# A change to a kernel

A Trainium2 kernel in raw Bass. Each change is traced through the code before it is run; then its result is given, and at the end why.

## The inputs

From the reference program:

~~~python
D_MODEL = 1024
BATCH = 1
SEQ = 512
DEPTH = 2
N_EVEN = (DEPTH + 1) // 2
N_ODD = DEPTH // 2
A_HEADS = 8
A_HEAD_DIM = 64
IDX_HEADS = 4
IDX_DIM = 64
TOPK_MAX = 256
Q_BLOCK = 128
B_HEADS = 4
B_DK = 64
B_DV = 128
GLA_RANK = 16
GLA_TAU = 16.0
GLA_CHUNK = 64
C_WIDTH = D_MODEL
CONV_WIDTH = 31
REL_BUCKETS = 32
REL_MAX_EXACT = 16
REL_MAX_DIST = 128
EPS = 1e-6
A_W = A_HEADS * A_HEAD_DIM
B_KW = B_HEADS * B_DK
B_VW = B_HEADS * B_DV
EVEN_SPLIT = [A_W, A_W, A_W, A_W,
              IDX_HEADS * IDX_DIM, IDX_DIM, IDX_HEADS,
              B_KW, B_KW, B_VW, B_VW, GLA_RANK]
EVEN_COLS = int(sum(EVEN_SPLIT))
ODD_SPLIT = [C_WIDTH, C_WIDTH, C_WIDTH]
ODD_COLS = int(sum(ODD_SPLIT))
MIX_W = A_W + B_VW
kernel_name = "hybrid_dsa_gla_conformer_block"
_drawn_inputs = setup_inputs
def setup_inputs(seed: int = 0) -> dict:
    key = jax.random.key(seed)
    ks = jax.random.split(key, 20)
    f32 = jnp.float32
    nrm = lambda k, shape, s: jax.random.normal(k, shape, f32) * s
    return {
        "x": nrm(ks[0], (BATCH, SEQ, D_MODEL), 1.0),
        "rel_bias": nrm(ks[1], (REL_BUCKETS, A_HEADS), 0.5),
        "norm_even": 1.0 + nrm(ks[2], (N_EVEN, D_MODEL), 0.02),
        "w_in_even": nrm(ks[3], (N_EVEN, D_MODEL, EVEN_COLS), D_MODEL ** -0.5),
        "w_gla_lr": nrm(ks[4], (N_EVEN, GLA_RANK, B_KW), GLA_RANK ** -0.5),
        "b_gla_lr": nrm(ks[5], (N_EVEN, B_KW), 0.1),
        "gla_norm": 1.0 + nrm(ks[6], (N_EVEN, B_DV), 0.02),
        "w_out_even": nrm(ks[7], (N_EVEN, MIX_W, D_MODEL), MIX_W ** -0.5),
        "norm_odd": 1.0 + nrm(ks[8], (N_ODD, D_MODEL), 0.02),
        "w_in_odd": nrm(ks[9], (N_ODD, D_MODEL, ODD_COLS), D_MODEL ** -0.5),
        "conv_w": nrm(ks[10], (N_ODD, CONV_WIDTH, C_WIDTH), CONV_WIDTH ** -0.5),
        "conv_b": nrm(ks[11], (N_ODD, C_WIDTH), 0.02),
        "conv_ln_g": 1.0 + nrm(ks[12], (N_ODD, C_WIDTH), 0.02),
        "conv_ln_b": nrm(ks[13], (N_ODD, C_WIDTH), 0.02),
        "w_out_odd": nrm(ks[14], (N_ODD, C_WIDTH, D_MODEL), C_WIDTH ** -0.5),
        "norm_f": 1.0 + nrm(ks[15], (D_MODEL,), 0.02),
    }
def setup_inputs(seed=0):
    import zlib
    import numpy as np
    out = dict(_drawn_inputs(seed))
    spreads = {}
    factors = {'norm_even': 2.949,
     'b_gla_lr': 2.97,
     'gla_norm': 6.568,
     'norm_odd': 6.336,
     'conv_b': 4.409,
     'conv_ln_g': 7.643,
     'conv_ln_b': 8.0,
     'norm_f': 2.864}
    for name, (base, spread) in spreads.items():
        noise = np.random.default_rng([zlib.crc32(name.encode()), seed]).standard_normal(out[name].shape)
        drawn = base * np.exp(spread * noise) if base else spread * noise
        out[name] = __import__('jax').numpy.asarray(drawn.astype(out[name].dtype))
    for name, factor in factors.items():
        out[name] = (out[name] * factor).astype(out[name].dtype)
    return out
~~~

## The kernel

This version passes the check below. Parts that the changes do not touch are left out, as marked.

~~~python
from contextlib import ExitStack
import concourse.bass as bass
from concourse import mybir
F32 = mybir.dt.float32
F32R = mybir.dt.float32r
BF16 = mybir.dt.bfloat16
I32 = mybir.dt.int32
U8 = mybir.dt.uint8
ALU = mybir.AluOpType
ACT = mybir.ActivationFunctionType
AX = mybir.AxisListType
P = 128
D = 1024
S = 512
KC = D // P
TB = S // P
EPS = 1e-6
AH, AD = 8, 64
IH, ID = 4, 64
BH, DK, DV = 4, 64, 128
RANK = 16
TAU = 16.0
TOPK = min(256, S // 4)
CW = 31
NB, MAXEX, MAXD = 32, 16, 128
PE_TAPS, POOL_TAPS = 4, 5
WARM_START, WARM_LN = 30, 40
NEG = -1.0e30
HIDDEN = -2.0e38
TAKEN = -3.0e38
C_QA, C_KA, C_VA, C_GA = 0, 512, 1024, 1536
C_QI = 2048
C_KI = C_QI + IH * ID
C_WI = C_KI + ID
C_QB = C_WI + IH
C_KB = C_QB + BH * DK
C_VB = C_KB + BH * DK
C_GB = C_VB + BH * DV
C_LR = C_GB + BH * DV
M_KI = ID + RANK + IH
B_FIRST = (4, 5, 6, 7, 0, 1, 2, 3)
def bucket_starts():
    import math
    first = {}
    for d in range(S):
        if d < MAXEX:
            b = d
        else:
            b = min(NB - 1, MAXEX + int(math.log(d / MAXEX) / math.log(MAXD / MAXEX) * (NB - MAXEX) + 1e-6))
        first.setdefault(b, d)
    return [first[b] for b in range(NB)]
def plan_slots():
    a = lambda m, c: ("a", (0,), [(0, m, c, 256)])
    b = lambda m, c, ks: [("b", ks[0:4], [(0, m, c, 512)]), ("b", ks[4:8], [(0, m, c, 512)])]
    up = tuple(range(KC))
    s = [a("e", C_QI),
         ("a", (0,), [(0, "e", C_KI, ID), (ID, "e", C_LR, RANK), (ID + RANK, "e", C_WI, IH)]),
         a("e", C_QB), a("e", C_KB)]
    s += b("e", C_VB, up)
    s += [a("e", C_QA), a("e", C_QA + 256), a("e", C_KA), a("e", C_KA + 256)]
    s += b("e", C_VA, up) + b("e", C_GB, up) + b("e", C_GA, up)
    s += b("oe", 0, B_FIRST) + b("oe", 512, B_FIRST)
# ... lines 63 to 67 left out
def hybrid_trunk(nc, x, rel_bias, norm_even, w_in_even, w_gla_lr, b_gla_lr, gla_norm, w_out_even,
                 norm_odd, w_in_odd, conv_w, conv_b, conv_ln_g, conv_ln_b, w_out_odd, norm_f, out):
    SLOTS = plan_slots()
    NS = len(SLOTS)
    WSRC = {"e": w_in_even[0], "oe": w_out_even[0], "o": w_in_odd[0], "oo": w_out_odd[0]}
    S_VB, S_QA, S_KA, S_VA, S_GB, S_GA, S_OE, S_ODD, S_OO = 4, 6, 8, 10, 12, 14, 16, 20, 32
    FIRST, evac_by = {}, []
    CHUNK, GATE = {}, {}
    for j, (kind, ks, pieces) in enumerate(SLOTS):
# ... lines 77 to 89 left out
            FIRST[j] = FIRST[j + 1] = len(evac_by)
            evac_by += ["residual" if j >= S_OE else "act"] * TB
    def evacs_through(g, who):
        return sum(1 for e in evac_by[:g + 1] if e == who)
    raw_full, n_in = {}, [0, 0]
    for j, (_, ks, pieces) in enumerate(SLOTS):
        n_in[j % 2] += 16 * len(pieces)
        raw_full[j] = n_in[j % 2]
    ctx = ExitStack()
    with ctx:
        def sb(name, shape, dt=F32):
            return ctx.enter_context(nc.sbuf_tensor(name, shape, dt))
        def sem(name):
            return ctx.enter_context(nc.semaphore(name))
        w_raw = [sb(f"w_raw{i}", [P, 2048]) for i in range(2)]
        w_hi = [sb(f"w_hi{i}", [P, 2048], F32R) for i in range(3)]
        w_lo = [sb(f"w_lo{i}", [P, 2048], F32R) for i in range(3)]
# ... lines 107 to 123 left out
        NROW = CW + 5
# ... lines 125 to 159 left out
        MASK_AT = (0, 128, 384, 768)
# ... lines 161 to 178 left out
        PADW = S + CW - 1
# ... lines 180 to 186 left out
        ln_diag = r_vb[:, 1024:1024 + S]
        ln_sq = [(r_qkb if c < 4 else r_va)[:, 512 * (c % 4):512 * (c % 4) + 512] for c in range(KC)]
        gate_s = lambda c: (r_qa if c < 4 else r_ka)[:, 512 * (c % 4):512 * (c % 4) + 512]
        nf_row = r_att[:, 0:D]
        sq_junk = r_att[:, D:2 * D]
        ROW_NE, ROW_NO, ROW_CB, ROW_LG, ROW_LB = CW, CW + 1, CW + 2, CW + 3, CW + 4
        def hx(tb, c):
            return (oa if c < 4 else ob)[:, tb, P * (c % 4):P * (c % 4) + P]
        bank = [ctx.enter_context(nc.psum_tensor(f"bank{i}", [P, 512], F32)) for i in range(8)]
        x_in = [sem(f"x_in{t}") for t in range(TB)]
        params_in = sem("params_in")
        rel_in = sem("rel_in")
        raw_in = [sem(f"raw_in{i}") for i in range(2)]
        table_in = sem("table_in")
        x_again = sem("x_again")
        nf_in = sem("nf_in")
        out_done = sem("out_done")
        pool_const = sem("pool_const")
        pool_chain = sem("pool_chain")
        hi_ready = sem("hi_ready")
        lo_ready = sem("lo_ready")
        squares = sem("squares")
        half_squares = sem("half_squares")
        var_ready = sem("var_ready")
        rstd_ready = sem("rstd_ready")
        normed = sem("normed")
# ... lines 213 to 277 left out
        mixed_b = sem("mixed_b")
        mixed_a = sem("mixed_a")
        scaled = sem("scaled")
        ln_silu = sem("ln_silu")
        m_ready = sem("m_ready")
        m_low_dve = sem("m_low_dve")
        y_ready = sem("y_ready")
        LEVELS = [64, 32, 16, 8, 4, 2, 1]
        ITEMS = ["k"] + LEVELS
        ITEM_STEP = {6: ["k"], 7: [64], 8: [32, 16], 9: [8, 4], 10: [2, 1]}
        ITEM_NO = {it: n for n, it in enumerate(ITEMS)}
        FILLS = ["k0", "k1"] + [(lv, h) for lv in LEVELS for h in range(BH)] + [(0, h) for h in range(BH)]
        OB_FILLS = [f"ob{t}{par}" for t in range(TB) for par in range(2)]
        FILLS += ["kv0", "kv1", "kv2"] + OB_FILLS
        FILL_NO = {f: n for n, f in enumerate(FILLS)}
        FILL_AT = {}
        for s_, its in ITEM_STEP.items():
# ... lines 295 to 298 left out
        LAST_FILL = {"k": FILL_NO["k1"], **{lv: FILL_NO[(lv, BH - 1)] for lv in LEVELS}}
        NSTEP = TB * AH
        ATT_S0 = S_GB
        def wait_slot_used(eng, j):
            if SLOTS[j][0] == "a":
                eng.wait_ge(group_done, FIRST[j] + (1 if j == 1 else 2))
            elif j % 2:
                eng.wait_ge(group_done, FIRST[j] + TB)
            else:
                eng.wait_ge(half_used, sum(1 for i in range(0, j + 1, 2) if SLOTS[i][0] == "b"))
        def proj_bank(g):
            return bank[g % 4 + (4 if g >= FIRST[S_ODD] else 0)]
        def odd_bank(n):
            return 4 + (FIRST[S_ODD] + n) % 4 if n < 4 else n - 4
        def mixed_bank(n):
            return (FIRST[S_OE] + n) % 4 if n < 4 else n
        M_LOW_DVE = (0, 2)
        def wait_m(eng, c):
            by_dve = sum(1 for k in M_LOW_DVE if k <= c)
            if c in M_LOW_DVE:
                eng.wait_ge(m_low_dve, by_dve)
            else:
                eng.wait_ge(hT_ready, 3 * KC + c + 1 - by_dve)
        JOB = {S_ODD + 1 + c: c for c in range(KC)}
        block = ctx.enter_context(nc.Block())
        @block.sync
        def _(sp):
            x_rows = x[0].rearrange("(t p) d -> t p d", p=P)
            for t in range(TB):
                sp.dma_start(x_t[:, t, :], x_rows[t]).then_inc(x_in[t], 16)
            sp.dma_start(param_rows[0:CW, :], conv_w[0]).then_inc(params_in, 16)
            for r, v in ((ROW_NE, norm_even), (ROW_NO, norm_odd), (ROW_CB, conv_b), (ROW_LG, conv_ln_g),
                         (ROW_LB, conv_ln_b)):
                sp.dma_start(param_rows[r:r + 1, :], v).then_inc(params_in, 16)
            sp.dma_start(small_rows[0:2, :], b_gla_lr[0].rearrange("(a n) -> a n", a=2)).then_inc(params_in, 16)
            sp.dma_start(small_rows[2:3, :], gla_norm).then_inc(params_in, 16)
            sp.dma_start(w_lr[ID:ID + RANK, :], w_gla_lr[0]).then_inc(params_in, 16)
            def load(j):
                kind, ks, pieces = SLOTS[j]
                if j >= 2:
                    sp.wait_ge(lo_ready, j - 1)
                for at, m, c0, n in pieces:
                    if kind == "a":
                        dst = w_raw[j % 2][:].rearrange("p (k n) -> p k n", k=KC)[:, :, at:at + n]
                        src = WSRC[m].rearrange("(k p) n -> p k n", p=P)[:, :, c0:c0 + n]
                    else:
                        dst = w_raw[j % 2][:].rearrange("p (k n) -> p k n", k=4)
                        src = WSRC[m].rearrange("(k p) n -> p k n", p=P)[:, ks[0]:ks[0] + 4, c0:c0 + n]
                    sp.dma_start(dst, src).then_inc(raw_in[j % 2], 16)
            load(0)
            sp.dma_start(rel_rows[:], rel_bias.rearrange("b h -> h b"),
                         allow_slow_non_contiguous=True).then_inc(rel_in, 16)
            load(1)
            for j in range(2, NS):
                if j == 4:
                    sp.wait_ge(ki_ready, 1)
                    sp.dma_start(kiT[ID:2 * ID, :], kiT[0:ID, :]).then_inc(ki_twice, 16)
                if j == 5:
                    sp.wait_ge(rev_ready, 1)
                    sp.wait_ge(normed, TB)
                    for h in range(AH):
                        row = bias_rev[h:h + 1, 127:127 + S]
                        src = bass.AP(row.tensor, row.offset, [list(row.ap[0]), [-1, P], [1, S]])
                        sp.dma_start(bias_tab[:, h, :], src).then_inc(table_in, 16)
                if j == S_OE + 2:
                    sp.wait_ge(logit_ready, NSTEP)
                    sp.dma_start(x_t, x[0].rearrange("(t p) d -> p t d", p=P)).then_inc(x_again, 16)
                if j == S_ODD + 4:
                    sp.wait_ge(half_squares, 2 * TB)
                    sp.dma_start(nf_row, norm_f.rearrange("(a n) -> a n", a=1).to_broadcast([P, D])).then_inc(nf_in, 16)
                load(j)
            out_rows = out[0].rearrange("(t p) d -> t p d", p=P)
            for t in range(TB):
                for half in range(2):
                    cols = slice(512 * half, 512 * half + 512)
                    sp.wait_ge(y_ready, 2 * t + half + 1)
                    sp.dma_start(out_rows[t][:, cols], x_t[:, t, cols]).then_inc(out_done, 16)
            sp.wait_ge(out_done, 16 * 2 * TB)
        @block.gpsimd
        def _(pool):
            chain = [0]
            def link(ins):
                chain[0] += 1
                ins.then_inc(pool_chain, 1)
                pool.wait_ge(pool_chain, chain[0])
            def affine(dst, src, op, fill, step, mult):
                return nc.gpsimd.affine_select(out=dst, in_=src, compare_op=op, fill=fill, base=0,
                                               pattern=[[step, P]], channel_multiplier=mult)
            link(nc.gpsimd.memset(ident[:], 0.0))
            link(affine(ident[:], ident[:], ALU.not_equal, 1.0, -1, 1))
            nc.gpsimd.memset(ones[:], 1.0).then_inc(pool_const, 1)
            link(nc.gpsimd.memset(minus_half[:], -0.5))
            nc.gpsimd.memset(ident_bf[:], 0.0).then_inc(pool_const, 1)
            pool.wait_ge(pool_const, 2)
            affine(ident_bf[:], ident_bf[:], ALU.not_equal, 1.0, -1, 1).then_inc(pool_const, 1)
            link(nc.gpsimd.memset(neg_mask[:, 0:P], 0.0))
            affine(neg_mask[:, 0:P], neg_mask[:, 0:P], ALU.is_ge, NEG, -1, 1).then_inc(pool_const, 1)
            nc.gpsimd.iota(iota_i, [[1, P]], base=0, channel_multiplier=0).then_inc(pool_const, 1)
            nc.gpsimd.iota(iota_p, [[0, P]], base=0, channel_multiplier=1).then_inc(pool_const, 1)
            def rsqrt(first, last, ready, value, done):
                pool.wait_ge(ready, value)
                nc.gpsimd.tensor_tensor(rstd[:, first:last], stat[:, first:last], minus_half[:, first:last],
                                        ALU.pow).then_inc(done, 1)
            def split_lo(j):
                pool.wait_ge(hi_ready, j + 1)
                if j >= 3:
                    wait_slot_used(pool, j - 3)
                if j == 1:
                    v = lambda t: t[:].rearrange("p (k n) -> p k n", k=KC)[:, :, 0:M_KI]
                else:
                    v = lambda t: t[:]
                nc.gpsimd.tensor_tensor(v(w_lo[j % 3]), v(w_raw[j % 2]), v(w_hi[j % 3]).bitcast(F32),
                                        ALU.subtract).then_inc(lo_ready, 1)
            for t in range(TB):
                rsqrt(t, t + 1, var_ready, t + 1, rstd_ready)
            split_lo(0)
            pool.wait_ge(xor_ready, 1)
            affine(ixor_up, ixor, ALU.is_gt, 0.0, 1, -1).then_inc(pool_const, 1)
            split_lo(1)
            pool.wait_ge(params_T, 1)
            pool.wait_ge(squares, TB)
            nc.gpsimd.memset(r_att[:], 0.0).then_inc(att_zero, 1)
            def diff(it):
                n = ITEM_NO[it]
                pool.wait_ge(bsum_ready, 1)
                if n >= 4:
                    pool.wait_ge(fill_done, LAST_FILL[ITEMS[n - 4]] + 1)
                dst = lin[n % 4]
                if it == "k":
                    dv = dst.rearrange("p (b c) -> p b c", c=P)
                    bv = bsum.rearrange("p (b c) -> p b c", c=P)
                    last = bv[:, :, P - 1:P].to_broadcast([P, 8, P])
                    nc.gpsimd.tensor_tensor(dv, last, bv, ALU.subtract).then_inc(diff_ready, 2)
                    return
                nb = D // (2 * it)
                dv = dst.rearrange("p (b c) -> p b c", c=2 * it)
                bv = bsum.rearrange("p (b c) -> p b c", c=2 * it)
                ref = bv[:, :, it - 1:it].to_broadcast([P, nb, it])
                nc.gpsimd.tensor_tensor(dv[:, :, 0:it], ref, bv[:, :, 0:it], ALU.subtract).then_inc(diff_ready, 1)
                nc.gpsimd.tensor_tensor(dv[:, :, it:], bv[:, :, it:], ref, ALU.subtract).then_inc(diff_ready, 1)
            def add_products(c):
                for k in range(POOL_TAPS):
                    n = POOL_TAPS * c + k
                    pool.wait_ge(sum_begun, c + 1)
                    pool.wait_ge(prod_ready, n + 1)
                    if k:
                        pool.wait_ge(pool_added, n)
                    nc.gpsimd.tensor_tensor(pool_acc[c % 3], pool_acc[c % 3], prod[n % 3], ALU.add).then_inc(pool_added, 1)
            def finish_conv(c):
                pool.wait_ge(dve_taps_done, c + 1)
                pool.wait_ge(pool_added, POOL_TAPS * (c + 1))
                nc.gpsimd.tensor_tensor(conv_y(c), conv_y(c), pool_acc[c % 3], ALU.add).then_inc(conv_done, 1)
            for s_ in range(NS):
                if s_ == S_OE + 3:
# ... lines 453 to 456 left out
                if s_ == S_OO - 1:
                    finish_conv(KC - 1)
                    pool.wait_ge(lnvar_ready, 1)
                    nc.gpsimd.tensor_tensor(rstd[:, 0:TB], ln_var[:], minus_half[:, 0:TB], ALU.pow).then_inc(lnrstd_ready, 1)
                if s_ + 2 < NS and s_ != 2:
                    split_lo(s_ + 2)
                if s_ == 2:
                    for n, tb in enumerate((1, 2, 3)):
                        pool.wait_ge(score_step, IH * (n + 1))
                        diag = score[tb][:, P * tb:P * tb + P]
                        affine(diag, diag, ALU.is_ge, HIDDEN, -1, 1).then_inc(causal_ready, 1)
# ... lines 468 to 476 left out
                if s_ == S_OO - 1:
                    for c in range(KC):
                        if c not in M_LOW_DVE:
                            pool.wait_ge(hT_hi_ready, 3 * KC + c + 1)
                            nc.gpsimd.tensor_tensor(hT_lo[:, c, :], m_f32[c], hT_hi[:, c, :].bitcast(F32),
                                                    ALU.subtract).then_inc(hT_ready, 1)
            for t in range(TB):
                rsqrt(t, t + 1, var_ready, 2 * TB + t + 1, rstd_ready)
        @block.scalar
        def _(act):
            chain = [0]
            def link(ins):
                chain[0] += 1
                ins.then_inc(act_chain, 1)
                act.wait_ge(act_chain, chain[0])
            def split_hi(j):
                act.wait_ge(raw_in[j % 2], raw_full[j])
                if j >= 3:
                    wait_slot_used(act, j - 3)
                if j == 1:
                    v = lambda t: t[:].rearrange("p (k n) -> p k n", k=KC)[:, :, 0:M_KI]
                else:
                    v = lambda t: t[:]
                nc.scalar.activation(v(w_hi[j % 3]), v(w_raw[j % 2]), ACT.Copy).then_inc(hi_ready, 1)
            def hT_high(rnd, order, bank_of, scale):
                for n, c in enumerate(order):
                    act.wait_ge(hT_in_bank, KC * rnd + n + 1)
                    nc.scalar.activation(hT_hi[:, c, :], bank[bank_of(n)][:], ACT.Copy,
                                         scale=scale(c)).then_inc(hT_hi_ready, 1)
            def empty(g, dst, rows=P, scale=1.0, func=ACT.Copy):
                act.wait_ge(group_done, g + 1)
                nc.scalar.activation(dst, proj_bank(g)[0:rows, :], func, scale=scale).then_inc(act_emptied, 1)
            for t in range(TB):
                act.wait_ge(x_in[t], 16)
                if t >= 2:
                    act.wait_ge(squares, t - 1)
                nc.scalar.activation(junk[t % 2], x_t[:, t, :], ACT.Square, accum_out=stat[:, t:t + 1]).then_inc(squares, 1)
            split_hi(0)
            act.wait_ge(pvec_ready, 2)
            hT_high(0, range(KC), lambda n: n, lambda c: pvec[:, c, ROW_NE:ROW_NE + 1])
            split_hi(1)
            def exps(it):
                n = ITEM_NO[it]
                act.wait_ge(diff_ready, 2 * (n + 1))
                nc.scalar.activation(lin[n % 4], lin[n % 4], ACT.Exp, scale=1.0 / TAU).then_inc(exp_ready, 1)
            def soft(n):
                act.wait_ge(max_ready, n + 1)
                if n >= 2:
                    act.wait_ge(probT_done, n - 1)
                w = P * (n // AH + 1)
                nc.scalar.activation(prob[n % 2][:, 0:w], logit[n % 2][:, 0:w], ACT.Exp, bias=neg_max[:, n:n + 1],
                                     accum_out=row_sum[:, n:n + 1]).then_inc(prob_ready, 1)
            for s_ in range(S_OE):
# ... lines 530 to 535 left out
                elif s_ == 1:
                    act.wait_ge(group_done, g + 1)
                    nc.scalar.activation(kiT[0:ID, :], proj_bank(g)[0:ID, :], ACT.Copy).then_inc(ki_ready, 1)
                    nc.scalar.activation(lwT[ID:M_KI, :], proj_bank(g)[ID:M_KI, :], ACT.Copy).then_inc(act_emptied, 1)
                elif s_ == 2:
                    empty(g, qbT[:, 0:S], scale=DK ** -0.5)
# ... lines 542 to 585 left out
                elif s_ == S_VA + 1:
                    act.wait_ge(mask_ready, 3)
                    for t in range(TB):
                        empty(g + t, va[:, t, :])
                    act.wait_ge(fill_emptied, len(FILLS))
                    soft(0)
                    soft(1)
                    for t in range(TB):
                        nc.scalar.activation(sq_b[t], ob[:, t, :], ACT.Square).then_inc(ob_squared, 1)
                elif s_ >= ATT_S0:
                    for u in range(TB):
# ... lines 597 to 600 left out
                        if s_ == S_GB + 1:
                            if u == 0:
                                act.wait_ge(fill_done, len(FILLS))
                            empty(g + u, gate_b[:, u, :])
                        if s_ == S_GA + 1 and u < TB - 1:
# ... lines 606 to 614 left out
            def row_squares(base, n0, half):
                for t in range(TB):
                    act.wait_ge(dve_emptied, base + TB * half + t + 1)
                    n = TB * half + t
                    if n0 + n:
                        act.wait_ge(half_squares, n0 + n)
                    nc.scalar.activation(sq_junk[:, 0:512], x_t[:, t, 512 * half:512 * half + 512], ACT.Square,
                                         accum_out=half_sq[:, n:n + 1]).then_inc(half_squares, 1)
# ... lines 623 to 628 left out
            def products(c):
                if c >= 3:
                    act.wait_ge(conv_done, c - 2)
                act.wait_ge(taps_done, c + 1)
                nc.scalar.activation(pool_acc[c % 3], bank[c % 3][:], ACT.Identity,
                                     bias=pvec[:, c, ROW_CB:ROW_CB + 1]).then_inc(sum_begun, 1)
                for k in range(POOL_TAPS):
                    tap, n = PE_TAPS + k, POOL_TAPS * c + k
                    if n >= 3:
                        act.wait_ge(pool_added, n - 2)
                    nc.scalar.activation(prod[n % 3], upad[c % 3][:, tap:tap + S], ACT.Copy,
                                         scale=pvec[:, c, tap:tap + 1]).then_inc(prod_ready, 1)
            def centre_squares():
                for c in range(KC):
                    act.wait_ge(centred, c + 1)
                    nc.scalar.activation(ln_sq[c], conv_y(c), ACT.Square).then_inc(lnsq_ready, 1)
            for s_ in range(S_ODD, S_OO):
# ... lines 646 to 660 left out
                else:
# ... lines 662 to 667 left out
                    if s_ < S_OO - 1:
                        empty(g + 1, gate_s(c + 1), func=ACT.Silu)
            def norm_silu(c):
                act.wait_ge(scaled, c + 1)
                nc.scalar.activation(conv_y(c), conv_y(c), ACT.Silu, scale=pvec[:, c, ROW_LG:ROW_LG + 1],
                                     bias=pvec[:, c, ROW_LB:ROW_LB + 1]).then_inc(ln_silu, 1)
            def m_high(c):
                act.wait_ge(m_ready, c + 1)
                nc.scalar.activation(hT_hi[:, c, :], m_f32[c], ACT.Copy).then_inc(hT_hi_ready, 1)
            for c in range(4):
                norm_silu(c)
            wait_slot_used(act, S_OO - 1)
            for c in range(4):
                m_high(c)
            norm_silu(4)
            norm_silu(5)
            empty(FIRST[S_OO - 1] + 1, gate_s(KC - 1), func=ACT.Silu)
            norm_silu(6)
            norm_silu(7)
            for c in range(4, KC):
                m_high(c)
# ... lines 689 to 693 left out
        def _(dve):
            chain = [0]
            def link(ins):
                chain[0] += 1
                ins.then_inc(dve_chain, 1)
                dve.wait_ge(dve_chain, chain[0])
            def scale_rows(t, count):
                dve.wait_ge(rstd_ready, count)
                nc.vector.tensor_scalar(oa[:, t, :], x_t[:, t, 0:512], rstd[:, t:t + 1], None, ALU.mult)
                nc.vector.tensor_scalar(ob[:, t, :], x_t[:, t, 512:], rstd[:, t:t + 1], None,
                                        ALU.mult).then_inc(normed, 1)
            def row_variance(t, n0, half):
                dve.wait_ge(half_squares, n0 + TB * half + t + 1)
                v = stat[:, t:t + 1]
                if half == 0:
                    link(nc.vector.tensor_scalar(v, half_sq[:, t:t + 1], 1.0 / D, EPS, ALU.mult, ALU.add))
                else:
                    nc.vector.scalar_tensor_tensor(out=v, in0=half_sq[:, TB + t:TB + t + 1], scalar=1.0 / D,
                                                   in1=v, op0=ALU.mult, op1=ALU.add).then_inc(var_ready, 1)
            def hT_low(rnd, order, bank_of, scale):
                for n, c in enumerate(order):
                    dve.wait_ge(hT_hi_ready, KC * rnd + n + 1)
                    nc.vector.scalar_tensor_tensor(
                        out=hT_lo[:, c, :], in0=bank[bank_of(n)][:], scalar=scale(c),
                        in1=hT_hi[:, c, :].bitcast(F32), op0=ALU.mult, op1=ALU.subtract).then_inc(hT_ready, 1)
            for t in range(TB + 1):
                if t == TB:
# ... lines 721 to 775 left out
            def topk_round(r):
                n = 6 * r
                for step in range(2):
                    for tb in (1, 2, 3):
                        if n >= 3:
                            dve.wait_ge(topk_step, n - 2)
                        if step == 0:
                            ins = nc.vector.max(top8[:, tb - 1, :], score[tb])
                        else:
                            ins = nc.vector.match_replace(score[tb], top8[:, tb - 1, :], score[tb], TAKEN)
                        ins.then_inc(topk_step, 1)
                        n += 1
            def topk_masks():
                dve.wait_ge(topk_step, 6 * ROUNDS)
                for tb in (1, 2, 3):
                    w = P * (tb + 1)
                    nc.vector.tensor_scalar(neg_mask[:, MASK_AT[tb]:MASK_AT[tb] + w], score[tb],
                                            0.5 * (HIDDEN + TAKEN), NEG, ALU.is_gt, ALU.mult).then_inc(mask_ready, 1)
            ROUNDS = TOPK // 8
            EARLY_ROUNDS = ROUNDS - 8
# ... lines 796 to 800 left out
            def operand(it):
                n = ITEM_NO[it]
                dve.wait_ge(exp_ready, n + 2)
                v = lin[n % 4]
                if it == "k":
                    nc.vector.tensor_tensor(v, v, kbT, ALU.mult).then_inc(operand_ready, 1)
                    return
                vv, kv, qv = (a.rearrange("p (b c) -> p b c", c=2 * it) for a in (v, kbT, qbT))
                nc.vector.tensor_tensor(vv[:, :, 0:it], vv[:, :, 0:it], kv[:, :, 0:it], ALU.mult)
                nc.vector.tensor_tensor(vv[:, :, it:], vv[:, :, it:], qv[:, :, it:],
                                        ALU.mult).then_inc(operand_ready, 1)
# ... lines 812 to 876 left out
            def logits(n):
                tb, h = divmod(n, AH)
                w = P * (tb + 1)
                dve.wait_ge(qk_done, n + 1)
                if n >= 2:
                    dve.wait_ge(prob_ready, n - 1)
                nc.vector.tensor_tensor_reduce(out=logit[n % 2][:, 0:w], in0=bank[4 + n % 2][:, 0:w],
                                               in1=bias_tab[:, h, S - w:S], scale=1.0, scalar=-3.0e38, op0=ALU.add,
                                               op1=ALU.max, accum_out=row_max[:, n:n + 1]).then_inc(logit_ready, 1)
                dve.wait_ge(logit_ready, n + 1)
                nc.vector.tensor_scalar(neg_max[:, n:n + 1], row_max[:, n:n + 1], -1.0, None,
                                        ALU.mult).then_inc(max_ready, 1)
            def empty_oa(tb):
                dve.wait_ge(pv_done, AH * (tb + 1))
                link(nc.vector.reciprocal(row_inv[:, AH * tb:AH * tb + AH], row_sum[:, AH * tb:AH * tb + AH]))
                inv = row_inv[:, AH * tb:AH * tb + AH].unsqueeze(2).to_broadcast([P, AH, AD])
                nc.vector.tensor_tensor(oa[:, tb, :].rearrange("p (h d) -> p h d", h=AH),
                                        bank[7][:].rearrange("p (h d) -> p h d", h=AH), inv,
                                        ALU.mult).then_inc(oa_emptied, 1)
# ... lines 896 to 957 left out
            def glu(c):
                g = FIRST[chunk_slots[c]]
                dve.wait_ge(act_emptied, evacs_through(g + 1, "act"))
                if c >= 3:
                    dve.wait_ge(prod_ready, POOL_TAPS * (c - 2))
                nc.vector.tensor_tensor(upad[c % 3][:, CW - 1:PADW], proj_bank(g)[:], sgl[c % 2],
                                        ALU.mult).then_inc(u_ready, 1)
            FIRST_TAP = PE_TAPS + POOL_TAPS
# ... lines 966 to 1007 left out
            dve.wait_ge(lnrstd_wide, 1)
            def m_low(c):
                dve.wait_ge(hT_hi_ready, 3 * KC + c + 1)
                nc.vector.tensor_tensor(hT_lo[:, c, :], m_f32[c], hT_hi[:, c, :].bitcast(F32),
                                        ALU.subtract).then_inc(m_low_dve, 1)
            for c in range(KC + 1):
                if c < KC:
                    nc.vector.tensor_tensor(conv_y(c), conv_y(c), bank[1][:], ALU.mult).then_inc(scaled, 1)
                if c >= 1:
                    dve.wait_ge(ln_silu, c)
                    if c - 4 in M_LOW_DVE:
                        m_low(c - 4)
                    dve.wait_ge(act_emptied, evacs_through(FIRST[S_OO] - (1 if c == KC else 2), "act"))
                    nc.vector.tensor_tensor(m_f32[c - 1], conv_y(c - 1), gate_s(c - 1), ALU.mult).then_inc(m_ready, 1)
            dve.wait_ge(nf_in, 16)
            def final_rows(t):
                dve.wait_ge(rstd_ready, 2 * TB + t + 1)
                for half in range(2):
                    cols = slice(512 * half, 512 * half + 512)
                    nc.vector.scalar_tensor_tensor(out=x_t[:, t, cols], in0=x_t[:, t, cols], scalar=rstd[:, t:t + 1],
                                                   in1=nf_row[:, cols], op0=ALU.mult, op1=ALU.mult).then_inc(y_ready, 1)
            residual(S_OO, lambda t, half: row_variance(t, 2 * TB, half), final_rows)
        @block.tensor
        def _(pe):
            pe.wait_ge(pool_chain, 2)
            def transpose_blocks(order, blocks, ready, bank_of):
                for n, t in blocks:
                    ready(n, t)
                    ins = nc.tensor.transpose(bank[bank_of(n)][:, P * t:P * t + P], hx(t, order[n]), ident[:])
                    if t == TB - 1:
                        ins.then_inc(hT_in_bank, 1)
            LOW, HIGH = range(4), range(4, KC)
# ... lines 1040 to 1043 left out
            def keep_clock(n, b):
                for _ in range(n):
                    nc.tensor.matmul(bank[b][:, 0:P], ident_bf[:], ident_bf[:], start=True, stop=True)
            def rows_normed(n, t):
                pe.wait_ge(normed, t + 1)
                if n == 7:
                    pe.wait_ge(pvec_ready, 2)
# ... lines 1051 to 1060 left out
            def bank_free(g):
                if g < 4:
                    pe.wait_ge(hT_ready, g + 1)
                    return
                if FIRST[S_ODD] <= g < FIRST[S_ODD] + 4:
                    pe.wait_ge(hT_ready, 2 * KC + g - FIRST[S_ODD] + 1)
                    return
                if evac_by[g - 4] == "act":
                    pe.wait_ge(act_emptied, evacs_through(g - 4, "act"))
                elif evac_by[g - 4] == "val":
                    pe.wait_ge(u_ready, evacs_through(g - 4, "val"))
                else:
                    pe.wait_ge(dve_emptied, evacs_through(g - 4, "residual"))
            def slot_ready(j):
                pe.wait_ge(lo_ready, j + 1)
            def group_a(j, i, hT_round=None, between={}):
                g = FIRST[j] + i
                bank_free(g)
                m = M_KI if j == 1 else P
                wh = w_hi[j % 3][:].rearrange("p (k n) -> p k n", k=KC)
                wl = w_lo[j % 3][:].rearrange("p (k n) -> p k n", k=KC)
                passes = ((wh, hT_hi), (wh, hT_lo), (wl, hT_hi))
                if j == 0 and i == 0:
                    order = [(k, q) for k in range(KC) for q in (0, 1)] + [(k, 2) for k in range(KC)]
                else:
                    order = [(k, q) for k in range(KC) for q in range(3)]
                for n, (k, q) in enumerate(order):
                    if hT_round is not None and q == 0:
                        pe.wait_ge(hT_ready, KC * hT_round + k + 1)
                    if j == 0 and i == 0 and (k, q) == (0, 2):
                        pe.wait_ge(lo_ready, 1)
                    if n in between:
                        between[n]()
                    w, h = passes[q]
                    ins = nc.tensor.matmul(proj_bank(g)[0:m, :], w[:, k, P * i:P * i + m], h[:, k, :],
                                           start=(n == 0), stop=(n == 3 * KC - 1))
                ins.then_inc(group_done, 1)
            def unit_b(j, t, part=(0, 4), hT_round=None):
                g = FIRST[j] + t
                ks = SLOTS[j][1]
                first, final = j % 2 == 0, j % 2 == 1
                if first and part[0] == 0:
                    bank_free(g)
                wh = w_hi[j % 3][:].rearrange("p (k n) -> p k n", k=4)
                wl = w_lo[j % 3][:].rearrange("p (k n) -> p k n", k=4)
                for i in range(*part):
                    k = ks[i]
                    if hT_round == 3:
                        wait_m(pe, k)
                    elif hT_round is not None:
                        pe.wait_ge(hT_ready, KC * hT_round + (i if first else 4 + i) + 1)
                    for q, (h, w) in enumerate(((hT_hi, wh), (hT_hi, wl), (hT_lo, wh))):
                        ins = nc.tensor.matmul(proj_bank(g)[:], h[:, k, P * t:P * t + P], w[:, i, :],
                                               start=(first and i == 0 and q == 0), stop=(final and i == 3 and q == 2))
                if part[1] == 4:
                    if final:
                        ins.then_inc(group_done, 1)
                    elif t == TB - 1:
                        ins.then_inc(half_used, 1)
            pe.wait_ge(hi_ready, 1)
            group_a(0, 0, hT_round=0)
            group_a(0, 1)
            slot_ready(1)
            group_a(1, 0)
            slot_ready(2)
            group_a(2, 0)
            pe.wait_ge(act_emptied, 3)
            pe.wait_ge(hT_ready, KC)
# ... lines 1129 to 1203 left out
            def fills(s_, half):
                for f in FILL_AT.get((s_, half), []):
                    fill(f)
# ... lines 1207 to 1221 left out
            def prob_transpose(n):
                tb = n // AH
                pe.wait_ge(prob_ready, n + 1)
                if n >= 1:
                    pe.wait_ge(probT_ready, n)
                for i in range(tb + 1):
                    ins = nc.tensor.transpose(bank[6][:, P * i:P * i + P], prob[n % 2][:, P * i:P * i + P], ident[:])
                ins.then_inc(probT_done, 1)
            def pv(n):
                tb, h = divmod(n, AH)
                pe.wait_ge(probT_ready, n + 1)
                if n == 0:
                    pe.wait_ge(act_emptied, evacs_through(FIRST[S_VA] + 3, "act"))
                if h == 0 and tb:
                    pe.wait_ge(oa_emptied, tb)
                for i in range(tb + 1):
                    ins = nc.tensor.matmul(bank[7][:, AD * h:AD * h + AD], probT[n % 2][:, P * i:P * i + P],
                                           va[:, i, AD * h:AD * h + AD], start=(i == 0), stop=(i == tb))
                ins.then_inc(pv_done, 1)
# ... lines 1241 to 1267 left out
            def rows_mixed(n, t):
                if n >= 4:
                    pe.wait_ge(mixed_a, 1 if t < TB - 1 else 2)
                if n == 7:
                    pe.wait_ge(oa_emptied, TB)
# ... lines 1273 to 1277 left out
            def odd_rows(n, t):
                pe.wait_ge(normed, TB + t + 1)
                if n >= 4:
                    pe.wait_ge(dve_emptied, 2 * TB)
            transpose_blocks(range(KC), ROWS_2, odd_rows, odd_bank)
            def pe_taps(c):
                pe.wait_ge(diag_ready, PE_TAPS * (c + 1))
                pe.wait_ge(u_ready, c + 1)
                if c >= 3:
                    pe.wait_ge(sum_begun, c - 2)
                for k in range(PE_TAPS):
                    ins = nc.tensor.matmul(bank[c % 3][:], tap_diag[c % 2][k], upad[c % 3][:, k:k + S],
                                           start=(k == 0), stop=(k == PE_TAPS - 1))
                ins.then_inc(taps_done, 1)
            def ln_sum(c):
                pe.wait_ge(conv_done, c + 1)
                ins = nc.tensor.matmul(bank[3][:], ones[:], conv_y(c), start=(c == 0), stop=(c == KC - 1))
                if c == KC - 1:
                    ins.then_inc(mean_done, 1)
            def square_sum(i):
                pe.wait_ge(lnsq_paired, i + 1)
                for t in range(TB):
                    ins = nc.tensor.matmul(bank[0][:, t:t + 1], ln_sq[2 * i][:, P * t:P * t + P], ones[:, 0:1],
                                           start=(i == 0 and t == 0), stop=(i == KC // 2 - 1),
                                           skip_group_check=True)
                if i == KC // 2 - 1:
                    ins.then_inc(lnvar_done, 1)
            def spread_rstd():
                pe.wait_ge(lndiag_ready, 1)
                for t in range(TB):
                    ins = nc.tensor.matmul(bank[1][:, P * t:P * t + P], ones[:], ln_diag[:, P * t:P * t + P],
                                           start=True, stop=True)
                ins.then_inc(lnrstd_wide, 1)
            def last_sums():
                ln_sum(KC - 2)
                ln_sum(KC - 1)
            LN_SUMS = {S_OO - 4: (0, 1, 2, 3), S_OO - 3: (4,), S_OO - 2: (5,)}
            for s_ in range(S_ODD, S_OO):
# ... lines 1316 to 1322 left out
                    group_a(s_, 1, between={3 * KC // 2: last_sums} if s_ == S_OO - 2 else {})
                else:
                    pe.wait_ge(sum_begun, KC)
                    group_a(s_, 0, between={4: lambda: square_sum(0), 12: lambda: square_sum(1),
                                            20: lambda: square_sum(2)})
                    square_sum(3)
                    group_a(s_, 1, between={10: spread_rstd})
            keep_clock(WARM_LN, 2)
            for s_ in range(S_OO, NS):
                slot_ready(s_)
                for t in range(TB):
                    unit_b(s_, t, hT_round=3 if s_ < S_OO + 2 and t == 0 else None)
_INS = ["x", "rel_bias", "norm_even", "w_in_even", "w_gla_lr", "b_gla_lr", "gla_norm", "w_out_even", "norm_odd",
        "w_in_odd", "conv_w", "conv_b", "conv_ln_g", "conv_ln_b", "w_out_odd", "norm_f"]
_OUTS = [((1, 512, 1024), "float32")]
def kernel(**inputs):
# ... lines 1339 to 1344 left out
    for name in _INS:
        a = _np.ascontiguousarray(inputs[name])
        arrays[f"in_{name}_dram"] = a
        args.append(nc.dram_tensor(f"in_{name}_dram", a.shape, _mybir.dt.from_np(a.dtype), kind="ExternalInput").ap())
    for i, (shape, dtype) in enumerate(_OUTS):
        dt = _mybir.dt.from_np(_np.dtype(dtype))
        args.append(nc.dram_tensor(f"out_{i}_dram", shape, dt, kind="ExternalOutput").ap())
# ... lines 1352 to 1355 left out
~~~

## The check

Each version is built for the chip and then run in the instruction-level simulator with its race detector on. The run must end, and the outputs must be finite and agree with the reference within bounds. A version can fail by a data race, a semaphore race, a deadlock, NaN or inf, wrong values, a read of memory that it has not written, or a refusal by the build. The simulator fills memory that was never written with NaN and refuses most reads of bytes that still belong to an earlier tile. The race detector takes semaphore waits and drains, with what follows from them, as order. Queue order serves between TensorE's matmuls and transposes, except in the row-tile case below; on another engine it does not order a compute instruction's write after an earlier compute instruction's read, whatever the distance. It also counts as data races, when nothing orders them, two engines on one PSUM bank and 32-partition quadrant, reads included; two matmuls from different row tiles of one tiling mode into one bank and quadrant; and two Pool instructions in which different Q7 cores both read or both write the same 16 partitions, the cores being counted from each operand's start partition. A wait on an engine's compute instruction covers its earlier compute instructions. Most reads of SBUF or PSUM bytes last written under another tensor's name are refused, padding included.

## Change 1, to the kernel above

~~~diff
--- before.py
+++ after.py
@@ -53,7 +53,7 @@
     a = lambda m, c: ("a", (0,), [(0, m, c, 256)])
     b = lambda m, c, ks: [("b", ks[0:4], [(0, m, c, 512)]), ("b", ks[4:8], [(0, m, c, 512)])]
     up = tuple(range(KC))
-    s = [a("e", C_QI),
+    s = [("a", (0,), [(0, "e", C_QI, P), (P, "e", C_QI + P, P)]),
          ("a", (0,), [(0, "e", C_KI, ID), (ID, "e", C_LR, RANK), (ID + RANK, "e", C_WI, IH)]),
          a("e", C_QB), a("e", C_KB)]
     s += b("e", C_VB, up)
@@ -190,6 +190,8 @@
         nf_row = r_att[:, 0:D]
         sq_junk = r_att[:, D:2 * D]
         ROW_NE, ROW_NO, ROW_CB, ROW_LG, ROW_LB = CW, CW + 1, CW + 2, CW + 3, CW + 4
+        def cols_k(t, c0, c1):
+            return t[:].rearrange("p (k n) -> p k n", k=KC)[:, :, c0:c1]
         def hx(tb, c):
             return (oa if c < 4 else ob)[:, tb, P * (c % 4):P * (c % 4) + P]
         bank = [ctx.enter_context(nc.psum_tensor(f"bank{i}", [P, 512], F32)) for i in range(8)]
@@ -203,6 +205,8 @@
         out_done = sem("out_done")
         pool_const = sem("pool_const")
         pool_chain = sem("pool_chain")
+        first_hi = sem("first_hi")
+        first_lo = sem("first_lo")
         hi_ready = sem("hi_ready")
         lo_ready = sem("lo_ready")
         squares = sem("squares")
@@ -281,6 +285,7 @@
         ln_silu = sem("ln_silu")
         m_ready = sem("m_ready")
         m_low_dve = sem("m_low_dve")
+        low_chunks_used = sem("low_chunks_used")
         y_ready = sem("y_ready")
         LEVELS = [64, 32, 16, 8, 4, 2, 1]
         ITEMS = ["k"] + LEVELS
@@ -409,9 +414,15 @@
                     v = lambda t: t[:]
                 nc.gpsimd.tensor_tensor(v(w_lo[j % 3]), v(w_raw[j % 2]), v(w_hi[j % 3]).bitcast(F32),
                                         ALU.subtract).then_inc(lo_ready, 1)
+            def first_half_lo(c0):
+                return nc.gpsimd.tensor_tensor(cols_k(w_lo[0], c0, c0 + P), cols_k(w_raw[0], c0, c0 + P),
+                                               cols_k(w_hi[0], c0, c0 + P).bitcast(F32), ALU.subtract)
             for t in range(TB):
                 rsqrt(t, t + 1, var_ready, t + 1, rstd_ready)
-            split_lo(0)
+            pool.wait_ge(first_hi, 1)
+            first_half_lo(0).then_inc(first_lo, 1)
+            pool.wait_ge(hi_ready, 1)
+            first_half_lo(P).then_inc(lo_ready, 1)
             pool.wait_ge(xor_ready, 1)
             affine(ixor_up, ixor, ALU.is_gt, 0.0, 1, -1).then_inc(pool_const, 1)
             split_lo(1)
@@ -490,7 +501,13 @@
                 ins.then_inc(act_chain, 1)
                 act.wait_ge(act_chain, chain[0])
             def split_hi(j):
-                act.wait_ge(raw_in[j % 2], raw_full[j])
+                if j:
+                    act.wait_ge(raw_in[j % 2], raw_full[j])
+                else:
+                    act.wait_ge(raw_in[0], 32)
+                    nc.scalar.activation(cols_k(w_hi[0], P, 2 * P), cols_k(w_raw[0], P, 2 * P),
+                                         ACT.Copy).then_inc(hi_ready, 1)
+                    return
                 if j >= 3:
                     wait_slot_used(act, j - 3)
                 if j == 1:
@@ -511,9 +528,11 @@
                 if t >= 2:
                     act.wait_ge(squares, t - 1)
                 nc.scalar.activation(junk[t % 2], x_t[:, t, :], ACT.Square, accum_out=stat[:, t:t + 1]).then_inc(squares, 1)
-            split_hi(0)
+            act.wait_ge(raw_in[0], 16)
+            nc.scalar.activation(cols_k(w_hi[0], 0, P), cols_k(w_raw[0], 0, P), ACT.Copy).then_inc(first_hi, 1)
             act.wait_ge(pvec_ready, 2)
             hT_high(0, range(KC), lambda n: n, lambda c: pvec[:, c, ROW_NE:ROW_NE + 1])
+            split_hi(0)
             split_hi(1)
             def exps(it):
                 n = ITEM_NO[it]
@@ -674,12 +693,17 @@
             def m_high(c):
                 act.wait_ge(m_ready, c + 1)
                 nc.scalar.activation(hT_hi[:, c, :], m_f32[c], ACT.Copy).then_inc(hT_hi_ready, 1)
-            for c in range(4):
-                norm_silu(c)
+            norm_silu(0)
+            norm_silu(1)
+            act.wait_ge(low_chunks_used, 1)
+            m_high(0)
+            norm_silu(2)
+            m_high(1)
+            norm_silu(3)
+            m_high(2)
+            m_high(3)
+            norm_silu(4)
             wait_slot_used(act, S_OO - 1)
-            for c in range(4):
-                m_high(c)
-            norm_silu(4)
             norm_silu(5)
             empty(FIRST[S_OO - 1] + 1, gate_s(KC - 1), func=ACT.Silu)
             norm_silu(6)
@@ -1015,8 +1039,8 @@
                     nc.vector.tensor_tensor(conv_y(c), conv_y(c), bank[1][:], ALU.mult).then_inc(scaled, 1)
                 if c >= 1:
                     dve.wait_ge(ln_silu, c)
-                    if c - 4 in M_LOW_DVE:
-                        m_low(c - 4)
+                    if c - 3 in M_LOW_DVE:
+                        m_low(c - 3)
                     dve.wait_ge(act_emptied, evacs_through(FIRST[S_OO] - (1 if c == KC else 2), "act"))
                     nc.vector.tensor_tensor(m_f32[c - 1], conv_y(c - 1), gate_s(c - 1), ALU.mult).then_inc(m_ready, 1)
             dve.wait_ge(nf_in, 16)
@@ -1073,7 +1097,7 @@
                     pe.wait_ge(dve_emptied, evacs_through(g - 4, "residual"))
             def slot_ready(j):
                 pe.wait_ge(lo_ready, j + 1)
-            def group_a(j, i, hT_round=None, between={}):
+            def group_a(j, i, hT_round=None, between={}, signal={}):
                 g = FIRST[j] + i
                 bank_free(g)
                 m = M_KI if j == 1 else P
@@ -1088,12 +1112,14 @@
                     if hT_round is not None and q == 0:
                         pe.wait_ge(hT_ready, KC * hT_round + k + 1)
                     if j == 0 and i == 0 and (k, q) == (0, 2):
-                        pe.wait_ge(lo_ready, 1)
+                        pe.wait_ge(first_lo, 1)
                     if n in between:
                         between[n]()
                     w, h = passes[q]
                     ins = nc.tensor.matmul(proj_bank(g)[0:m, :], w[:, k, P * i:P * i + m], h[:, k, :],
                                            start=(n == 0), stop=(n == 3 * KC - 1))
+                    if n + 1 in signal:
+                        ins.then_inc(signal[n + 1], 1)
                 ins.then_inc(group_done, 1)
             def unit_b(j, t, part=(0, 4), hT_round=None):
                 g = FIRST[j] + t
@@ -1117,8 +1143,9 @@
                         ins.then_inc(group_done, 1)
                     elif t == TB - 1:
                         ins.then_inc(half_used, 1)
-            pe.wait_ge(hi_ready, 1)
+            pe.wait_ge(first_hi, 1)
             group_a(0, 0, hT_round=0)
+            slot_ready(0)
             group_a(0, 1)
             slot_ready(1)
             group_a(1, 0)
@@ -1326,7 +1353,7 @@
                     group_a(s_, 0, between={4: lambda: square_sum(0), 12: lambda: square_sum(1),
                                             20: lambda: square_sum(2)})
                     square_sum(3)
-                    group_a(s_, 1, between={10: spread_rstd})
+                    group_a(s_, 1, between={10: spread_rstd}, signal={12: low_chunks_used})
             keep_clock(WARM_LN, 2)
             for s_ in range(S_OO, NS):
                 slot_ready(s_)
~~~

### Trace

Step 1. The hunks in order.
- `plan_slots`: slot 0 goes from one 256-column piece to two pieces of 128 (`P`) columns. This touches `raw_in[0]` counts and the `w_raw[0]` loads.
- New helper `cols_k`: a column view of a `[P, 2048]` slot buffer.
- New semaphores `first_hi`, `first_lo`, `low_chunks_used`.
- Pool: `split_lo(0)` becomes two halves, signalling `first_lo` and then `lo_ready`.
- ACT `split_hi`: j == 0 waits `raw_in[0]` at 32 and converts columns 128..255 only.
- ACT start: waits `raw_in[0]` at 16, converts columns 0..127, signals `first_hi`; `split_hi(0)` moves after `hT_high(0, ...)`.
- ACT end: `norm_silu`, `m_high` reordered, with `low_chunks_used` waited for before chunk 0.
- DVE: `m_low(c - 4)` becomes `m_low(c - 3)`.
- PE: `group_a` gets `signal`; the first group waits `first_hi` and `first_lo`; `slot_ready(0)` is added; the S_OO-1 second group signals at 12.

Step 2. Counts of `raw_in[0]`. The counter is `n_in[j % 2] += 16 * len(pieces)`. Slot 0 now has 2 pieces, so `raw_full[0]` is 32; slot 2 has one piece, so `raw_full[2]` is 48. Slot 1 has 3 pieces, so `raw_full[1]` is 48 on the other semaphore, unchanged. The waits for later slots follow the formula. The hard-coded 32 matches `raw_full[0]`. The filling of FIRST is left out in part, so whether it looks at the piece count is not visible.

Step 3. What does the wait at 16 prove? `load(0)` runs j = 0, so `if j >= 2` puts no wait in front. Its loop issues, first trip, `at=0`: a DMA into columns 0..127 of each k of `w_raw[0]`, `.then_inc(raw_in[j % 2], 16)`. Second trip, `at=128`: a DMA into columns 128..255, the same `raw_in[0]`, plus 16. Nothing stands between the two `sp.dma_start` calls, so both are in flight together. ACT then executes `act.wait_ge(raw_in[0], 16)` and reads `cols_k(w_raw[0], 0, P)`, the bytes of the first DMA alone.

Can the second DMA meet that wait? The Trainium skill's DMA page says completion is not FIFO per issuing engine, and that two in-flight DMAs sharing one semaphore can pass such a wait early, since the later one's per-engine increments fill the count. The value 16 can be eight from each, or all from the second. Any order between the two would have to come from a wait on SP, and there is none. Thus the wait can be met by different increments, and the ACT read of columns 0..127 is not ordered after the first DMA's write.

Step 4. Did something earlier on ACT already wait for that first piece? Before it come only `act.wait_ge(x_in[t], 16)` and `squares` waits. `x_in[t]` is a separate semaphore per tile, and those DMAs precede `load(0)`. They say nothing about the weight piece. The suspicion of Step 3 stands.

Step 5. How do the printed older waits differ? Slot 1's three pieces are waited for only at their total, 48, and from j = 2 on slot j's loads are issued after `sp.wait_ge(lo_ready, j - 1)`, that is after the previous contents were consumed. So those counts have one meaning; the new 16 is the first partial count here over two concurrent DMAs.

Step 6. The rest of the slot 0 path. `first_hi` 1 is followed by Pool's `first_half_lo(0)` and `first_lo`. Then `hi_ready` 1, after `raw_in[0]` at 32, precedes `first_half_lo(P)` and `lo_ready` 1. `load(2)` waits `lo_ready` 1, and a wait on the second Pool instruction covers the first, so `w_raw[0]` is not overwritten early. PE: `group_a(0, 0)` uses `w[:, k, 0:128]` after `first_hi`, and (0, 2), the first low-weight pass in its order, after `first_lo`; `group_a(0, 1)` uses columns 128..255 after `slot_ready(0)`, which follows `hi_ready` 1. Each half is written before it is read.

Does moving `split_hi(0)` behind `hT_high` form a cycle? `hT_high` needs `pvec_ready` and `hT_in_bank`; the printed producer of the latter, the PE transposes, precedes `pe.wait_ge(first_hi, 1)`. No cycle is visible there.

Operands: the column views step the partition only in dim 0, and the Pool instructions touch SBUF only, so PSUM is not involved.

Step 7. The end of the layer-norm path. `signal={12: ...}` fires on n = 11. For S_OO-1, order is k-major with three passes, so n = 11 is (k=3, q=2): chunks 0..3 of `hT_hi` and `hT_lo` are all read by then. Chunk 0 to 3 writes by `m_high` follow `low_chunks_used`, and chunks 4..7 still follow `wait_slot_used`. n = 11 is not the last matmul, so `group_done` stays on n = 23.

Is there a cycle? `spread_rstd` is issued at n = 10, before the signal, so `lnrstd_wide` and the first two counts of `scaled` do not need the ACT reordering. The Pool low parts wait `hT_hi_ready`, which inherits the order.

Step 8. DVE interleave. First trip that matters, c = 1: `ln_silu` 1, then `m_ready` 1; ACT's `m_high(0)` needs exactly that. c = 3: `ln_silu` 3 needs `norm_silu(2)`, issued after `m_high(0)`, and `m_low(0)` waits `hT_hi_ready` 3*KC+1, already issued. Middle, c = 5: `ln_silu` 5 needs `norm_silu(4)`, behind `m_high(2)` and `m_high(3)`, which need `m_ready` 3 and 4 from c = 3 and 4; `m_low(2)` waits 3*KC+3. Last, c = 8: c - 3 = 5 is not in (0, 2), and the gate wait is met by the `empty` placed before `norm_silu(6)`. All counts close. `hT_hi_ready` still rises in chunk order 0..7. The placement of `m_f32` is left out; its readers and writers keep their `m_ready` order.

Step 9. Weighing. The start-up wait of Step 3 is a fault on every schedule in the sense of order: two DMAs without order between them increment the same semaphore, and one wait at 16 takes either. It would be met very early. Its consequence is an unordered read of `w_raw[0]`, but the defect sits in the wait, so a semaphore race is the forecast report, with a plain data race on `w_raw[0]` the next likeliest. The later reordering appears sound. The forecast is a failure by a semaphore race.

Verdict before the run: it fails with a semaphore race (chance of passing: 6 in 100).

### Result

The version failed with a semaphore race.

~~~text
SemaphoreRace: Activation (I-583) waits for semaphore $106 raw_in0 >= 16, which can be met by SP (I-65) (incremented it to 16) and also by SP (I-66) (incremented it to 32): on hardware the wait may pass after either.
~~~

## Trying a fix

Step 3 found this fault: SP's I-65 and I-66 are slot 0's two DMAs, and either can meet ACT's wait (I-583) for `raw_in0 >= 16`. The first piece needs its own semaphore, with `raw_full` no longer counting that piece on `raw_in[0]`.

~~~diff
--- before.py
+++ after.py
@@ -94,5 +94,5 @@
     raw_full, n_in = {}, [0, 0]
     for j, (_, ks, pieces) in enumerate(SLOTS):
-        n_in[j % 2] += 16 * len(pieces)
+        n_in[j % 2] += 16 * (len(pieces) - (1 if j == 0 else 0))
         raw_full[j] = n_in[j % 2]
     ctx = ExitStack()
@@ -206,4 +206,5 @@
         pool_const = sem("pool_const")
         pool_chain = sem("pool_chain")
+        first_raw = sem("first_raw")
         first_hi = sem("first_hi")
         first_lo = sem("first_lo")
@@ -350,5 +351,5 @@
                         dst = w_raw[j % 2][:].rearrange("p (k n) -> p k n", k=4)
                         src = WSRC[m].rearrange("(k p) n -> p k n", p=P)[:, ks[0]:ks[0] + 4, c0:c0 + n]
-                    sp.dma_start(dst, src).then_inc(raw_in[j % 2], 16)
+                    sp.dma_start(dst, src).then_inc(first_raw if j == 0 and at == 0 else raw_in[j % 2], 16)
             load(0)
             sp.dma_start(rel_rows[:], rel_bias.rearrange("b h -> h b"),
@@ -505,5 +506,5 @@
                     act.wait_ge(raw_in[j % 2], raw_full[j])
                 else:
-                    act.wait_ge(raw_in[0], 32)
+                    act.wait_ge(raw_in[0], raw_full[0])
                     nc.scalar.activation(cols_k(w_hi[0], P, 2 * P), cols_k(w_raw[0], P, 2 * P),
                                          ACT.Copy).then_inc(hi_ready, 1)
@@ -529,5 +530,5 @@
                     act.wait_ge(squares, t - 1)
                 nc.scalar.activation(junk[t % 2], x_t[:, t, :], ACT.Square, accum_out=stat[:, t:t + 1]).then_inc(squares, 1)
-            act.wait_ge(raw_in[0], 16)
+            act.wait_ge(first_raw, 16)
             nc.scalar.activation(cols_k(w_hi[0], 0, P), cols_k(w_raw[0], 0, P), ACT.Copy).then_inc(first_hi, 1)
             act.wait_ge(pvec_ready, 2)
~~~

Only the first piece increments `first_raw`, so its wait at 16 has one meaning. `raw_in[0]` now reaches 16 for slot 0 and 32 for slot 2, whose load follows `lo_ready` 1 and thus ACT's wait. The risks are one more semaphore, left-out lines that use these counts, and a fault in the reordered end that the first report hid. The printed orders there close, so a pass is likely. Chance of passing: 87 in 100.

The patched version passed the check.

The pass confirms the split counts: 16 on `first_raw`, then 16 and 32 on `raw_in[0]`. It also bears out the forecast for the reordered end in the simulator; the patched version was not run on a chip. The patch cures the fault and adds no wait. It gives up one more semaphore and keeps both DMAs in flight together, with ACT's early start on the first piece. The printed lines show no other place to mend.

## Why change 1 failed

The rule: while two DMAs in flight increment one semaphore, a wait below their joint total does not say which has landed. The error message says as much of this wait, and the Trainium skill's DMA page agrees: completion is not FIFO per issuing engine. Before the change slot 0 was one DMA, waited for at its whole count, `raw_full[0]` = 16. That page reports stale reads measured on trn2, so a chip could compute with unloaded weights.

The trace in hindsight. The forecast was right, and Step 3 decided it. Steps 2 and 5 recount correctly: 32, 48 and 48. In Step 7 n = 11 is k = 3, q = 2, and Step 8's counts hold. One clause of Step 3 goes too far: "all from the second". Both loads span 128 partitions and so, by the Trainium skill's DMA page, use all 16 engines, where each engine's increment lands only after its earlier writes, the first DMA's increment among them. Eight from each still meets the wait, so the conclusion stands.

Step 2 leaves open whether `FIRST` looks at the piece count. Step 6's "precedes `pe.wait_ge(first_hi, 1)`" rests partly on left-out lines, since the calls that start the first transposes are not printed; Step 8 also leaves open the placement of `m_f32`. The patched version keeps the two pieces, the moved `split_hi(0)` and the ACT and DVE reordering and passed, which settles these doubts for the simulator.

To carry over. When one load is split into pieces so that an engine can start on the first, check that no other piece in flight increments the semaphore on which the first is waited for. Pieces that are waited for only at their joint total, as slot 1's three are, may share one.
